# A change to a kernel

A Trainium2 kernel in raw Bass. Each change is traced through the code before it is run; then its result is given, and at the end why.

## The inputs

From the reference program:

~~~python
D_MODEL = 1024
BATCH = 1
SEQ = 1024
DEPTH = 1
D_MIX = D_MODEL
D_POOL = D_MIX // 2
POOL_WINDOWS = (2, 4, 8, 16)
N_POOL_GROUPS = len(POOL_WINDOWS)
POOL_GROUP = D_POOL // N_POOL_GROUPS
HEAD_DIM = 64
D_ATTN = D_MIX - D_POOL
N_HEADS = D_ATTN // HEAD_DIM
N_KV_HEADS = 2
GQA_GROUP = N_HEADS // N_KV_HEADS
D_KV = N_KV_HEADS * HEAD_DIM
WINDOW = 128
BLOCK = 128
IN_WIDTHS = (D_POOL, D_POOL, D_ATTN, D_KV, D_KV, D_ATTN)
D_IN = sum(IN_WIDTHS)
EPS = 1e-6
NEG_INF = -1e30
ROPE_THETA = 10000.0
RMS_EPS = 1e-6
NEG_INF_2 = -1e30
MLA_HEADS = 8
MLA_Q_RANK = 256
MLA_KV_RANK = 128
MLA_NOPE_DIM = 64
MLA_ROPE_DIM = 32
MLA_V_DIM = 64
MLA_QK_DIM = MLA_NOPE_DIM + MLA_ROPE_DIM
MLA_WIDTH = MLA_HEADS * MLA_V_DIM
Q_BLOCK = 128
DIL_CONFIGS = ((128, 1), (512, 4), (2048, 16))
DIL_GROUPS = len(DIL_CONFIGS)
DIL_HEADS_PER_GROUP = 8
DIL_HEAD_DIM = 64
DIL_HEADS = DIL_GROUPS * DIL_HEADS_PER_GROUP
DIL_QKV_WIDTH = DIL_HEADS * DIL_HEAD_DIM
IN_WIDTH = sum(IN_SPLITS)
def setup_inputs(seed=0):
    out = dict(first_inputs(seed))
    for name, value in second_inputs(seed + 1).items():
        if name != "x":
            out[name + "_2"] = value
    return out
def setup_inputs(seed=0):
    import zlib
    import numpy as np
    out = dict(_drawn_inputs(seed))
    spreads = {}
    factors = {'attn_sinks': 6.001,
     'attn_norm_g_2': 8.0,
     'b_gate_2': 8.0,
     'mla_q_norm_g_2': 8.0,
     'mla_kv_norm_g_2': 8.0,
     'w_uq_2': 2.814,
     'final_norm_g_2': 2.667}
    for name, (base, spread) in spreads.items():
        noise = np.random.default_rng([zlib.crc32(name.encode()), seed]).standard_normal(out[name].shape)
        drawn = base * np.exp(spread * noise) if base else spread * noise
        out[name] = __import__('jax').numpy.asarray(drawn.astype(out[name].dtype))
    for name, factor in factors.items():
        out[name] = (out[name] * factor).astype(out[name].dtype)
    return out
~~~

## The kernel

This version passes the check below. Parts that the changes do not touch are left out, as marked.

~~~python
from contextlib import ExitStack
import concourse.bass as bass
import numpy as np
from concourse import mybir
F32 = mybir.dt.float32
F32R = mybir.dt.float32r
I32 = mybir.dt.int32
ALU = mybir.AluOpType
ACT = mybir.ActivationFunctionType
AX_X = mybir.AxisListType.X
P = 128
S = 1024
D = 1024
KT = D // P
TT = S // P
COLS = 512
# ... lines 17 to 20 left out
HD = 64
POOL_W = (2, 4, 8, 16)
PAD = 16
G = 4
# ... lines 25 to 27 left out
MLA_R = 32
# ... lines 29 to 35 left out
Q_SCALE = float(MLA_QK) ** -0.5
# ... lines 37 to 64 left out
        "c_inv": np.ascontiguousarray(inv, np.float32),
        "c_freq": np.ascontiguousarray(np.concatenate([f32, f16])[None, :], np.float32),
        "c_ident": np.eye(P, dtype=np.float32),
    }
def hybrid_blocks_kernel(nc, x, w_in, pool_w, pool_scale, attn_sinks, w_out, norm_pre, norm_post,
                         positions, attn_norm_g, w_in_2, b_gate, q_norm_g, kv_norm_g, w_uq, w_ukv,
                         w_o_mla, w_o_dil, w_out_2, final_norm_g,
                         c_swa, c_mask, c_inv, c_freq, c_ident, out):
    ctx = ExitStack()
# ... lines 74 to 87 stand in the diff
        "masked": (("swa_masked", 16), ("d_masked", 48)),
        "row_max": (("swa_max", 16), ("d_max", 48)),
        "exponentials": (("swa_exp", 64), ("d_exp", 192)),
        "probs_transposed": (("swa_T", 16), ("d_T", 48)),
# ... lines 92 to 98 stand in the diff
    for b in range(2):
        shared[f"x_tile_in{b}"] = ((f"x_back{b}", 64), (f"x1_back{b}", 64))
        shared[f"tile_out{b}"] = ((f"x1_out{b}", 64), (f"d_store{b}", 192))
    alias = {}
    for own, users in shared.items():
        base = 0
        for name, count in users:
            alias[name] = own, base
            base += count
    def sem(name):
        name = alias.get(name, (name, 0))[0]
        if name not in sems:
            sems[name] = ctx.enter_context(nc.semaphore(name))
        return sems[name]
    def after(name, count):
        return sem(name), alias.get(name, (name, 0))[1] + count
# ... lines 115 to 118 left out
    def panel(w, c0, n=COLS):
        return [(k, n, w[:, k:k + CHUNK_K, c0:c0 + n]) for k in range(0, KT, CHUNK_K)]
    off2 = np.cumsum([0, C_Q, C_KV, MLA_R, 512, DIL_QKV, DIL_QKV, DIL_QKV, 512, D, D]).tolist()
    o_c, _, _, o_zm, o_q, o_k, o_v, o_zd, o_gm, o_gd, _ = off2
    panels = []
    index = {}
    def add(name, chunks):
        index[name] = len(panels)
# ... lines 127 to 155 left out
    x1_d = nc.dram_tensor("x1_scr", [S, D], F32, kind="Internal").ap()
# ... lines 157 to 159 left out
    g_d = nc.dram_tensor("gate_scr", [2 * D, S], F32, kind="Internal").ap()
# ... lines 161 to 171 left out
    ps = ctx.enter_context(nc.psum_tensor("ps", [P, 8, COLS], F32))
    ident = sb("ident", [P, P])
    stage = sb("w_stage", [P, STAGE, CHUNK_K, COLS])
    wh = sb("w_hi", [P, 2, KT, COLS], F32R)
    wl = sb("w_lo", [P, 2, KT, COLS], F32R)
    small = sb("small", [P, 88])
    EPS_C = small[:, 87:88]
    spare_c = small[:, 86:87]
    ssq, rstd = small[:, 0:8], small[:, 8:16]
# ... lines 181 to 186 left out
    ssq2 = small[:, 72:80]
# ... lines 188 to 201 left out
    junk = sb("x_sq", [P, D], F32, s0)
# ... lines 203 to 228 left out
    ysq = sb("y_sq", [P, D], F32, s3)
# ... lines 230 to 316 left out
    Mh, Ml = (sb(f"mergedT_{x}", [P, KT, S], F32R, b3) for x in ("hi", "lo"))
# ... lines 318 to 325 left out
    xo = sb("block_out", [P, TT, D], F32, s12)
    osq = sb("block_out_sq", [P, COLS], F32, s12)
    fin = sb("final", [P, 2, D], F32, s12)
    gfin = sb("gain_final", [P, D], F32, s12)
# ... lines 330 to 407 left out
    for u_, (g_, kind, _) in enumerate(D_UNITS):
        last_use[index[f"{kind}{g_}"]] = "d_done", u_ + 1
# ... lines 410 to 429 left out
    first_chunk = {name: chunk_end[i] - len(panels[i]) for name, i in index.items()}
    x_tok = x[0].rearrange("(t p) d -> t p d", p=P)
    @block.sync
    def _(sp):
        def head_load(h):
            Q, K = (x_[:].bitcast(F32) for x_ in (heads_q[h % 2], heads_k[h % 2]))
            nope, rope = slice(HD * h, HD * h + HD), slice(16 * h, 16 * h + 16)
# ... lines 437 to 442 left out
            if h >= 2:
                sp.wait_ge(*after("m_scored", TT * (h - 1)))
            for dst, src in moves:
                sp.dma_start(dst, src).then_inc(sem(f"head_in{h % 2}"), 16)
        def values_load():
            rows = v_d.rearrange("(t p) c -> p t c", p=P)
            for half in range(2):
                ts = slice(4 * half, 4 * half + 4)
                sp.dma_start(V2[:, ts].rearrange("p t h a c -> p t (h a c)").bitcast(F32), rows[:, ts, :]).then_inc(sem("v_in"), 16)
        for t in (1, 3):
            sp.dma_start(xt[:, t, :], x_tok[t]).then_inc(sem(f"x_in{t}"), 16)
        sp.dma_start(ident[:], c_ident).then_inc(sem("ident_in"), 16)
        for r, m, vec in vectors:
            sp.dma_start(vec_rows[r:r + m, :], vec[0].rearrange("(k p) -> k p", p=P)).then_inc(sem("vectors_in"), 16)
        n = 0
        for chunks in panels:
            for k, cols, src in chunks:
                if n == first_chunk["od"] + 2:
                    for r in range(SLOTS):
                        sp.wait_ge(*after(f"stage_out{r}", stage_total[r]))
                    sp.wait_ge(*after("dg_done", TT))
                    values_load()
                    sp.wait_ge(*after("dg_spill", 64))
                    head_load(0)
                if n == first_chunk["om"] + 2:
                    sp.wait_ge(*after("g_done", 48))
# ... lines 469 to 474 left out
                if n >= STAGE:
                    sp.wait_ge(*after("w_split", n - STAGE + 1))
                sp.dma_start(stage[:, n % STAGE, :, 0:cols], src).then_inc(sem(f"w_landed{n % STAGE}"), 16)
                n += 1
                if n == STAGE:
                    for t in range(4, TT):
                        sp.dma_start(xt[:, t, :], x_tok[t]).then_inc(sem(f"x_in{t}"), 16)
                if n == STAGE + 2:
                    with nc.allow_non_contiguous_dma(reason="vectors of one value a partition"):
                        for dst, vec in consts:
                            sp.dma_start(dst, vec).then_inc(sem("const"), 16)
                if n == STAGE + 8:
                    sp.wait_ge(*after("x_T", 16))
# ... lines 488 to 493 stand in the diff
            hi, lo = (x_[:, j, :] for x_ in dil_halves[half])
            if low:
                pool.wait_ge(*after("dil_hi", 4 * half + j + 1))
                nc.gpsimd.tensor_tensor(lo, lo.bitcast(F32), hi.bitcast(F32), ALU.subtract).then_inc(sem("dil_lo"), 1)
            else:
                pool.wait_ge(*after(f"dil_in{half}", 32))
                nc.gpsimd.tensor_scalar(hi, hi.bitcast(F32), 1.0, 0.0, ALU.mult, ALU.add).then_inc(sem("dil_hi"), 1)
        def split_high(n, parts):
            pool.wait_ge(*after(f"w_landed{n % STAGE}", 16 * (n // STAGE + 1)))
            for raw_, hi_, _ in parts:
                last = nc.gpsimd.tensor_scalar(hi_, raw_, 1.0, 0.0, ALU.mult, ALU.add)
            last.then_inc(sem("w_high"), 1)
        def split_low(n, parts, end=True):
            pool.wait_ge(*after("w_high", n + 1))
            for raw_, hi_, lo_ in parts:
                last = nc.gpsimd.tensor_tensor(lo_, raw_, hi_.bitcast(F32), ALU.subtract)
            if end:
                last.then_inc(sem("w_split"), 1)
        def m_gate(b):
# ... lines 513 to 515 left out
            nc.gpsimd.tensor_tensor(dst, dst, zm[0:HD, b % 4, :], ALU.mult).then_inc(sem("m_out"), 1)
        def zero_rows(h):
            for i, (x_, r0) in enumerate(((heads_q[h], HD + MLA_R), (heads_k[h], HD))):
# ... lines 519 to 521 left out
        def mla_loop(n, parts):
            pool.wait_ge(*after("g_done", 48))
            zero_rows(1)
            pool.wait_ge(*after("heads_zeroed", 4))
            for k in range(n_t):
                pool.wait_ge(*after("m_recip", k + 1))
                nc.gpsimd.tensor_scalar(pm[k % 2][:], pm[k % 2][:], m_sum[:, k % 8:k % 8 + 1], 0.0,
                                        ALU.mult, ALU.add).then_inc(sem("m_normed"), 1)
# ... lines 530 to 544 left out
        for p, chunks in enumerate(panels):
            if p == index["om"]:
# ... lines 547 to 553 left out
            for ci, (k, cols, src) in enumerate(chunks):
                raw = stage[:, (n + ci) % STAGE, :, 0:cols]
                hi = wh[:, p % 2, k:k + CHUNK_K, 0:cols]
                lo = wl[:, p % 2, k:k + CHUNK_K, 0:cols]
                parts = [(raw, hi, lo)]
                if p == index["q"]:
# ... lines 560 to 562 left out
                if p == index["mla"] and ci < 2:
                    parts = []
                    for i in range(CHUNK_K):
                        heads = raw[:, i].rearrange("p (h c) -> p h c", c=MLA_QK)
                        parts.append((heads[:, :, 0:HD], *(w[:, p % 2, i, 256 * ci:256 * ci + 256].rearrange("p (h c) -> p h c", c=HD)
                                                           for w in (wh, wl))))
                        for a in range(2):
                            f0, c0 = HD + 16 * a, P * a + 64 * ci
                            parts.append((heads[:, :, f0:f0 + 16], *(w[:, p % 2, 2 + i, c0:c0 + 64].rearrange("p (h f) -> p h f", f=16)
                                                                     for w in (wh, wl))))
# ... lines 573 to 587 left out
    def _(pe):
        def panel_ready(name):
            pe.wait_ge(*after("w_split", chunk_end[index[name]]))
# ... lines 591 to 594 left out
        def three_passes(acc, pairs):
            m = None
            for i, (ah, al, bh, bl) in enumerate(pairs):
                for j, (a, b) in enumerate(((ah, bh), (ah, bl), (al, bh))):
                    m = pe.matmul(acc, a, b, start=(i == 0 and j == 0),
                                  stop=(i == len(pairs) - 1 and j == 2))
            return m
# ... lines 602 to 606 left out
        def tok_unit(name, acc, hh, hl, toks, cols=COLS):
            s = index[name] % 2
            return three_passes(acc, [(toks(hh, k), toks(hl, k), wh[:, s, k, 0:cols], wl[:, s, k, 0:cols])
                                      for k in range(KT)])
        def plain_cols(m):
            return lambda w, s, k: w[:, s, k, P * m:P * m + P]
        def plain_toks(t):
            return lambda h, k: h[:, k, P * t:P * t + P]
# ... lines 615 to 849 left out
                m.then_inc(sem("g_done"), 1)
# ... lines 851 to 900 left out
        def d_proj(slot):
# ... lines 902 to 904 left out
            toks = value_tiles(g)[t][1] if kind == "v" else group_toks(g, t)
# ... lines 906 to 949 left out
        def d_values(g, i):
# ... lines 951 to 953 left out
            if i == 0:
                pe.wait_ge(*after("d_read", D_UNITS.index((g, "q", 0))))
# ... lines 956 to 998 left out
        def m_scores(i):
# ... lines 1000 to 1009 left out
            for j, (a, b) in enumerate(passes):
# ... lines 1011 to 1025 left out
        def m_values(b, part):
# ... lines 1027 to 1036 left out
            for i, (a, p) in enumerate(ops):
# ... lines 1038 to 1040 left out
        def y2_unit(u):
# ... lines 1042 to 1052 left out
            elif u >= 8:
                pe.wait_ge(*after("y2_read", u - 7))
            s = index[name] % 2
            c = P * (m_ % 4)
            for k in range(4):
# ... lines 1058 to 1063 left out
                w_hi, w_lo = (w[:, s, 4 * (m_ // 4) + k, c:c + P] for w in (wh, wl))
                for j, (a, b) in enumerate(((w_hi, h_), (w_hi, l_), (w_lo, h_))):
                    m = pe.matmul(ps[:, u % 8, :], a, b, start=(k == 0 and j == 0), stop=(k == 3 and j == 2))
            m.then_inc(sem("y2_done"), 1)
# ... lines 1068 to 1076 left out
            if 5 <= j:
                m_values((j - 5) // 2, (j - 5) % 2)
            if 2 <= j < n_t + 2:
                m_transposes(j - 2)
        for u in range(5, 4 * KT):
            y2_unit(u)
        for half, name in enumerate(("p0", "p1")):
            panel_ready(name)
            for t in range(TT):
                u = TT * half + t
# ... lines 1087 to 1093 stand in the diff
            act.dma_start(xt[:, t, :], x_tok[t]).then_inc(sem(f"x_in{t}"), 16)
        act.wait_ge(*after("zeroed", 1))
        act.activation(spare_c, EPS_C, ACT.Sqrt, scale=1.0 / D, bias=EPS_C)
        def x_root(t):
            act.wait_ge(*after(f"x_in{t}", 16))
            act.activation(junk[:], xt[:, t, :], ACT.Square, accum_out=ssq[:, t:t + 1]).then_inc(sem("x_sq"), 1)
            act.wait_ge(*after("x_sq", t + 1))
            act.activation(rstd[:, t:t + 1], ssq[:, t:t + 1], ACT.Sqrt, scale=1.0 / D, bias=EPS_C).then_inc(sem("x_root"), 1)
        def x_hi(n, k):
            act.wait_ge(*after("x_T", n * KT + k + 1))
            act.activation(hTh[:, k, COLS * n:COLS * n + COLS], ps[:, 4 + k % 4, :], ACT.Copy,
                           scale=gain_pre[:, k:k + 1]).then_inc(sem("x_hi"), 1)
        def u_evac(u):
            n, g = divmod(u, 4)
            act.wait_ge(*after("u_done", u + 1))
            act.activation(uT[:, g, PAD + COLS * n:PAD + COLS * n + COLS], ps[:, u % 4, :],
                           ACT.Copy).then_inc(sem("u_evac"), 1)
# ... lines 1111 to 1113 left out
        for k in range(KT):
            x_hi(0, k)
        for t in range(4, TT):
            x_root(t)
        for k in range(4):
            x_hi(1, k)
        for g in range(4):
            u_evac(g)
            if g % 2:
                for k in (g + 3, g + 4):
                    x_hi(1, k)
        for u in range(4, 8):
            u_evac(u)
        for u in range(8):
            act.wait_ge(*after("pg_done", u + 1))
            if u >= 2:
                act.wait_ge(*after("pg_mul", u - 1))
            act.activation(sg1[:, u % 2, :], ps[:, u % 2, :], ACT.Silu).then_inc(sem("pg_evac"), 1)
        for g in range(4):
            act.wait_ge(*after("pg_mul", 2 * g + 2))
            act.dma_start(pool_d[P * g:P * g + P, :], pmT[:, g, :]).then_inc(sem("pool_spill"), 16)
        act.wait_ge(*after("pool_spill", 64))
# ... lines 1136 to 1138 left out
        for u in range(8):
            act.wait_ge(*after("qkv_done", u + 1))
            m, n = divmod(u, HALF)
            sl = slice(COLS * n, COLS * n + COLS)
            dst = (kT[:, sl], vT[:, sl])[m] if u < 4 else qT[:, u - 4, 0:COLS]
            act.activation(dst, ps[:, u % 4, :], ACT.Copy, scale=HD ** -0.5 if u >= 4 else 1.0).then_inc(sem("qkv_evac"), 1)
            if u == 4:
                act.wait_ge(*after("v1_T", 2))
                for half in range(2):
                    act.activation(v1[:, 4 * half:4 * half + 4, :], ps[:, 4 + half, :], ACT.Copy).then_inc(sem("v1_evac"), 1)
        def fill_evac(f):
            name, n = FILL[f // 4]
            sl = slice(COLS * n, COLS * n + COLS)
            act.wait_ge(*after("fill_done", f + 1))
            if name == "q":
                act.activation(qT[:, f % 4, sl], ps[:, 6 + f % 2, :], ACT.Copy, scale=HD ** -0.5).then_inc(sem("fill_evac"), 1)
# ... lines 1155 to 1159 left out
        def swa_pT(i):
# ... lines 1161 to 1165 left out
            if nb == 1:
                act.activation(pT[:, 0:8:2, :], src[:, 0:8:2, :], ACT.Copy).then_inc(sem("swa_pT"), 1)
            else:
                act.activation(pT[:], src, ACT.Copy).then_inc(sem("swa_pT"), 1)
# ... lines 1170 to 1174 left out
        def pool_hi(u):
            n, k = divmod(u, 4)
            act.wait_ge(*after(f"pool_back{u % 2}", 16 * (u // 2 + 1)))
            act.activation(mTh[:, k, COLS * n:COLS * n + COLS], pmR[:, u % 2, :], ACT.Copy).then_inc(sem("pool_hi"), 1)
        def attn_hi(t):
            act.wait_ge(*after("swa_aT", t + 1))
            tk = slice(P * t, P * t + P)
            act.activation(mTh[:, 4:, tk], aT[:, :, tk], ACT.Copy).then_inc(sem("attn_hi"), 1)
        for i in range(steps + 4):
            if i < steps:
# ... lines 1185 to 1187 left out
                for j in range(G):
                    h = G * hh + j
                    act.activation(pr[:, i % 2, j, 0:nk], pr[:, i % 2, j, 0:nk], ACT.Exp,
                                   bias=st[:, t % 2, 0, h:h + 1], accum_out=st[:, t % 2, 1, h:h + 1]).then_inc(sem("swa_exp"), 1)
# ... lines 1192 to 1204 left out
        act.dma_start(gpost[:], norm_post[0:1, :].to_broadcast([P, D])).then_inc(sem("gpost"), 16)
# ... lines 1206 to 1213 left out
        def x1_root(t):
            if t >= 1:
                act.wait_ge(*after("x1_sq", t))
            act.wait_ge(*after("y_sq", t + 1))
            act.activation(ysq[:], x1[:, t % 2, :], ACT.Square, accum_out=ssq2[:, t:t + 1]).then_inc(sem("x1_sq"), 1)
            act.wait_ge(*after("x1_sq", t + 1))
            act.activation(ssq2[:, t:t + 1], ssq2[:, t:t + 1], ACT.Sqrt, scale=1.0 / D, bias=EPS_C).then_inc(sem("x1_root"), 1)
        def x1_hi(n):
            for k in range(KT):
                u = n * KT + k
                act.wait_ge(*after("x1_T", u + 1))
                act.activation(h2h[:, k, COLS * n:COLS * n + COLS], ps[:, Y_BANKS[u % 4] + 1, :], ACT.Copy,
                               scale=gain_2[:, k:k + 1]).then_inc(sem("x1_hi"), 1)
        x_back(0)
        x_back(1)
        for t in range(TT):
            act.wait_ge(*after("y_done", t + 1))
            if t >= 1:
                act.wait_ge(*after("y_sq", t))
            if t >= 2:
                act.wait_ge(*after("x1_sq", t - 1))
            act.activation(ysq[:].rearrange("p (b c) -> p b c", b=2), ps[:, Y_BANKS[t % 4]:Y_BANKS[t % 4] + 2, :], ACT.Square,
                           accum_out=ssq[:, t:t + 1]).then_inc(sem("y_sq"), 1)
            act.wait_ge(*after("y_sq", t + 1))
            act.activation(rstd[:, t:t + 1], ssq[:, t:t + 1], ACT.Sqrt, scale=1.0 / D, bias=EPS_C).then_inc(sem("y_root"), 1)
# ... lines 1239 to 1266 left out
                act.activation(c_sq[:, 0:w], c_sb[:, t, c0:c0 + w], ACT.Square, accum_out=c_ss[:, i, t:t + 1]).then_inc(sem("c_sqd"), 1)
# ... lines 1268 to 1322 left out
        def prep_high(x):
# ... lines 1324 to 1329 left out
            scale = 1.0
# ... lines 1331 to 1335 left out
            if kind == "c" and n < 2:
                dst, src, scale = cqh[:, n, sl], bank, gain_q[:, n:n + 1]
            elif kind == "c" and n == 2:
                dst, src, scale = ckh[:, sl], bank, gain_kv
# ... lines 1340 to 1346 left out
            else:
                dst, src = stage_half(x, 0), bank
                if kind == "n":
                    scale = Q_SCALE
# ... lines 1351 to 1380 left out
        def d_exp(g, i):
# ... lines 1382 to 1385 left out
            for j in range(G):
                h = G * hh + j
                o = osb[:, t % 2, :]
                act.activation(prd[:, i % 2, j, 0:nk], prd[:, i % 2, j, 0:nk], ACT.Exp, bias=o[:, COLS + h:COLS + h + 1],
                               accum_out=o[:, COLS + H1 + h:COLS + H1 + h + 1]).then_inc(sem("d_exp"), 1)
        def d_pT(g, i):
# ... lines 1392 to 1399 left out
            elif blocks[0][1] < P:
                w = blocks[0][1]
                act.activation(pTd[0:w, 0:8:2, :], src[0:w, 0:8:2, :], ACT.Copy)
                act.activation(pTd[:, 1:8:2, :], src[:, 1:8:2, :], ACT.Copy).then_inc(sem("d_pT"), 1)
            else:
                act.activation(pTd[:], src, ACT.Copy).then_inc(sem("d_pT"), 1)
# ... lines 1406 to 1409 left out
        for slot in range(D_SLOTS):
            done = unit_before(slot)
            if done and done[3] == "v":
# ... lines 1413 to 1418 left out
                act.activation(vd[:, t, :], ps[:, u % 2, :], ACT.Copy).then_inc(sem("d_read"), 1)
# ... lines 1420 to 1459 left out
        def zm_load(b):
# ... lines 1461 to 1463 left out
            else:
                act.wait_ge(*after("g_done", 48))
# ... lines 1466 to 1477 left out
        def m_half(b):
# ... lines 1479 to 1481 left out
            act.activation(am[0:HD, b % 4, :], ps[HD:P, 6 + b % 2, 0:256], ACT.Copy).then_inc(sem("m_half"), 1)
        for j in range(n_t + 5):
            if j >= 7 and j % 2:
                m_half((j - 7) // 2)
            if 2 <= j < n_t + 2:
# ... lines 1487 to 1489 left out
                for half in range(2):
                    act.wait_ge(*after("m_T", 2 * k + half + 1))
                    act.activation(PTh[:, (k // 2) % 2, 4 * half:4 * half + 4, P * (k % 2):P * (k % 2) + P],
                                   ps[:, 4 + half, :].rearrange("p (j c) -> p j c", c=P), ACT.Copy).then_inc(sem("m_hi"), 1)
# ... lines 1494 to 1497 left out
            if j < n_t:
                act.wait_ge(*after("m_max", j + 1))
                act.activation(pm[j % 2][:].rearrange("p (b c) -> p b c", b=2), ps[:, 2 * (j % 2):2 * (j % 2) + 2, :], ACT.Exp,
                               bias=rstd[:, j % 8:j % 8 + 1], accum_out=m_sum[:, j % 8:j % 8 + 1]).then_inc(sem("m_exp"), 1)
# ... lines 1502 to 1520 left out
        def mixer_hi(x_):
            act.wait_ge(*after(f"mixer_in{x_ % 2}", 16 * (x_ // 2 + 1)))
            act.activation(ah[:, x_, :], raw[:, x_ % 2, :], ACT.Copy).then_inc(sem("mixers_hi"), 1)
        def gates_in(u):
            o, r = divmod(u, 2 * KT)
            n, m_ = divmod(r, KT)
            if u >= 4:
                act.wait_ge(*after("y2_read", u - 3))
            r0 = D * (1 - o) + P * m_
# ... lines 1530 to 1548 left out
        for u in range(2 * KT):
            n, m_ = divmod(u, KT)
            act.wait_ge(*after("merged", u + 1))
            act.activation(Mh[:, m_, COLS * n:COLS * n + COLS], yg[:], ACT.Copy).then_inc(sem("merged_hi"), 1)
            if u + 4 < 2 * KT:
                gates_in(2 * KT + u + 4)
        out_tok = out[0].rearrange("(t p) d -> t p d", p=P)
        act.wait_ge(*after("y2_done", 4 * KT))
        act.wait_ge(*after("merged_lo", 2 * KT))
        for t in range(TT):
            act.dma_start(xo[:, t, :], x1_tok[t]).then_inc(sem(f"x1_back{t}"), 16)
        act.dma_start(gfin[:], final_norm_g.rearrange("(a d) -> a d", a=1).to_broadcast([P, D])).then_inc(sem("gfin"), 16)
# ... lines 1561 to 1567 stand in the diff
                act.wait_ge(*after("o_sq", u))
            act.activation(osq[:], xo[:, t, COLS * half:COLS * half + COLS], ACT.Square,
                           accum_out=(ssq, ssq2)[half][:, t:t + 1]).then_inc(sem("o_sq"), 1)
            if half:
                act.wait_ge(*after("o_total", t + 1))
# ... lines 1573 to 1581 stand in the diff
        def in_turn(ins):
            ins.then_inc(sem("vector_step"), 1)
            turns_taken[0] += 1
            dve.wait_ge(sem("vector_step"), turns_taken[0])
        nc.vector.memset(EPS_C, EPS).then_inc(sem("zeroed"), 1)
        for g in range(4):
            nc.vector.memset(uT[:, g, 0:PAD], 0.0)
        for t in range(TT):
            dve.wait_ge(*after("x_root", t + 1))
            nc.vector.reciprocal(rstd[:, t:t + 1], rstd[:, t:t + 1]).then_inc(sem("x_rstd"), 1)
            dve.wait_ge(*after("x_rstd", t + 1))
            nc.vector.tensor_scalar(xt[:, t, :], xt[:, t, :], rstd[:, t:t + 1], None, ALU.mult).then_inc(sem("x_scaled"), 1)
# ... lines 1594 to 1597 left out
            if t in (3, TT - 1):
                for u in range(2 * (t - 3), 2 * (t - 3) + KT):
                    k, n = u % KT, u // KT
                    sl = slice(COLS * n, COLS * n + COLS)
                    dve.wait_ge(*after("x_hi", u + 1))
                    nc.vector.scalar_tensor_tensor(hTl[:, k, sl], ps[:, 4 + u % 4, :], gain_pre[:, k:k + 1],
                                                   hTh[:, k, sl].bitcast(F32), ALU.mult, ALU.subtract).then_inc(sem("x_evac"), 1)
# ... lines 1605 to 1608 left out
        in_turn(nc.vector.tensor_scalar(sinks_n, sinks_p, -1.0, None, ALU.mult))
        dve.wait_ge(*after("pool_c", 80))
        def pool_mul(u):
            g, n = divmod(u, 2)
            sl = slice(COLS * n, COLS * n + COLS)
            dve.wait_ge(*after("mix_done", u + 1))
            nc.vector.tensor_scalar(pmT[:, g, sl], ps[:, 4 + u % 2, :], pscale[:, g:g + 1], None,
                                    ALU.mult).then_inc(sem("mix_evac"), 1)
        def pool_finish(g):
            pool_mul(2 * g)
            pool_mul(2 * g + 1)
            for n in range(HALF):
                u = 2 * g + n
                sl = slice(COLS * n, COLS * n + COLS)
                dve.wait_ge(*after("pg_evac", u + 1))
                dve.wait_ge(*after("mix_evac", u + 1))
                nc.vector.tensor_tensor(pmT[:, g, sl], pmT[:, g, sl], sg1[:, u % 2, :], ALU.mult).then_inc(sem("pg_mul"), 1)
        for g, w in enumerate(POOL_W):
            dve.wait_ge(*after("u_evac", 5 + g))
            src, d, bufs = uT[:, g, :], 1, [sA, sB]
            while d < w:
                dst = bufs[0][:]
                in_turn(nc.vector.tensor_tensor(dst[:, PAD:], src[:, PAD:], src[:, PAD - d:PAD + S - d], ALU.add))
# ... lines 1632 to 1635 left out
            in_turn(nc.vector.scalar_tensor_tensor(pooled[:, g % 2, :], src[:, PAD:], 1.0 / w, uT[:, g, PAD:],
                                                ALU.mult, ALU.subtract))
            in_turn(nc.vector.tensor_tensor(edge_t[:], src[:, PAD:2 * PAD], edge[:, g, :], ALU.mult))
            in_turn(nc.vector.tensor_tensor(pooled[:, g % 2, 0:PAD], edge_t[:], uT[:, g, PAD:2 * PAD], ALU.subtract))
# ... lines 1640 to 1647 left out
        def softmax_in(i):
            t, hh = divmod(i, HH)
            hs = slice(G * hh, G * hh + G)
# ... lines 1651 to 1663 left out
        def normalise(i):
# ... lines 1665 to 1673 left out
            nc.vector.tensor_tensor(dst, ps[:, 4, 0:256].rearrange("p (a j d) -> p a j d", a=2, d=HD),
                                    st[:, t % 2, 1, hs].rearrange("p (a j) -> p a j", a=2).unsqueeze(3).to_broadcast([P, 2, 2, HD]),
                                    ALU.mult).then_inc(sem("swa_out"), 1)
        def back(t):
# ... lines 1678 to 1680 left out
            nc.vector.tensor_tensor(dst, ps[:, 5, :].rearrange("p (j c) -> p j c", c=P), dst, ALU.mult).then_inc(sem("swa_aT"), 1)
# ... lines 1682 to 1703 left out
        def x1_scale(t):
            dve.wait_ge(*after("x1_root", t + 1))
            nc.vector.reciprocal(ssq2[:, t:t + 1], ssq2[:, t:t + 1]).then_inc(sem("x1_rstd"), 1)
            dve.wait_ge(*after("x1_rstd", t + 1))
            nc.vector.tensor_scalar(xt2[:, t, :], x1[:, t % 2, :], ssq2[:, t:t + 1], None, ALU.mult).then_inc(sem("x1_scaled"), 1)
        def x1_lo(n):
            for k in range(KT):
                u = n * KT + k
                sl = slice(COLS * n, COLS * n + COLS)
                dve.wait_ge(*after("x1_hi", u + 1))
                nc.vector.scalar_tensor_tensor(h2l[:, k, sl], ps[:, Y_BANKS[u % 4] + 1, :], gain_2[:, k:k + 1],
                                               h2h[:, k, sl].bitcast(F32), ALU.mult, ALU.subtract).then_inc(sem("x1_evac"), 1)
        for t in range(TT):
            dve.wait_ge(*after("y_root", t + 1))
            nc.vector.reciprocal(rstd[:, t:t + 1], rstd[:, t:t + 1]).then_inc(sem("y_rstd"), 1)
            dve.wait_ge(*after("y_rstd", t + 1))
            nc.vector.scalar_tensor_tensor(yn[:].rearrange("p (b c) -> p b c", b=2), ps[:, Y_BANKS[t % 4]:Y_BANKS[t % 4] + 2, :], rstd[:, t:t + 1],
                                           gpost[:].rearrange("p (b c) -> p b c", b=2), ALU.mult, ALU.mult).then_inc(sem("y_read"), 1)
            dve.wait_ge(*after("y_read", t + 1))
            dve.wait_ge(*after(f"x_back{t % 2}", 16 * (t // 2 + 1)))
            if t >= 2:
                dve.wait_ge(*after(f"x1_out{t % 2}", 16 * (t // 2)))
                dve.wait_ge(*after("x1_scaled", t - 1))
# ... lines 1727 to 1768 left out
                                        ALU.mult).then_inc(sem("c_scaled"), 1)
# ... lines 1770 to 1799 left out
        def prep_low(x):
            kind, i, n = PREP[x]
            bank = ps[:, 4 + x % 4, :]
            if kind == "t":
                dve.wait_ge(*after("prepared", x + 1))
                nc.vector.tensor_scalar((cosT, sinT)[i][:, COLS * n:COLS * n + COLS], bank, Q_SCALE, None,
                                        ALU.mult).then_inc(sem("prep_read"), 1)
# ... lines 1807 to 1809 left out
            if kind == "c" and n < 2:
                last = nc.vector.scalar_tensor_tensor(cql[:, n, sl], bank, gain_q[:, n:n + 1], cqh[:, n, sl].bitcast(F32),
                                                      ALU.mult, ALU.subtract)
            elif kind == "c" and n == 2:
                last = nc.vector.scalar_tensor_tensor(ckl[:, sl], bank, gain_kv, ckh[:, sl].bitcast(F32), ALU.mult, ALU.subtract)
            else:
                lo, hi = stage_low(x)
                if kind == "n":
                    last = nc.vector.scalar_tensor_tensor(lo, bank, Q_SCALE, hi, ALU.mult, ALU.subtract)
                elif kind == "v":
                    last = nc.vector.tensor_tensor(lo, bank.rearrange("p (h c) -> p h c", c=HD), hi, ALU.subtract)
                else:
                    last = nc.vector.tensor_tensor(lo, bank[0:MLA_R] if kind == "c" else bank, hi, ALU.subtract)
            last.then_inc(sem("prep_read"), 1)
# ... lines 1824 to 1831 left out
        def rotate(u, r, g, t):
# ... lines 1833 to 1835 left out
            nc.vector.tensor_tensor(rc[:].rearrange("p (h f) -> p h f", f=FREQS), src, cos, ALU.mult).then_inc(sem("rope_cos"), 1)
            nc.vector.tensor_tensor(rs[:].rearrange("p (h f) -> p h f", f=FREQS), src, sin, ALU.mult).then_inc(sem("d_read"), 1)
# ... lines 1838 to 1845 left out
        def d_soft(g, i):
# ... lines 1847 to 1853 left out
            for b in range(2):
                sc = ps[:, 3 + b, :].rearrange("p (j k) -> p j k", j=2)[:, :, 0:nk]
                mask = masks[:, mc:mc + nk].unsqueeze(1).to_broadcast([P, 2, nk])
                last = nc.vector.tensor_tensor(dst[:, b::2, :], sc, mask, ALU.add)
            last.then_inc(sem("d_masked"), 1)
# ... lines 1859 to 1861 left out
            c0 = COLS + G * hh
            nc.vector.tensor_reduce(osb[:, t % 2, c0:c0 + G], dst, AX_X, ALU.max, negate=True).then_inc(sem("d_max"), 1)
# ... lines 1864 to 1884 left out
        in_turn(nc.vector.tensor_tensor(joint[:], nm[0], nm[1], ALU.min))
        in_turn(nc.vector.tensor_tensor(joint[:], joint[:], nm[2], ALU.min))
# ... lines 1887 to 1889 left out
        for g in range(3):
            in_turn(nc.vector.tensor_tensor(den[g], den[g], coef[:, g], ALU.mult))
        in_turn(nc.vector.tensor_tensor(dsum[:], den[0], den[1], ALU.add))
        in_turn(nc.vector.tensor_tensor(dsum[:], dsum[:], den[2], ALU.add))
        in_turn(nc.vector.reciprocal(dsum[:], dsum[:]))
        for g in range(3):
            in_turn(nc.vector.tensor_tensor(coef[:, g], coef[:, g], dsum[:], ALU.mult))
        dve.wait_ge(*after("zd_in", 64))
        def gate(t):
            dve.wait_ge(*after("jointT", t + 1))
            nc.vector.tensor_tensor(dgT[:, :, P * t:P * t + P], ps[:, 4 + t % 2, :].rearrange("p (j c) -> p j c", c=P),
                                    zdT[:, :, P * t:P * t + P], ALU.mult).then_inc(sem("dg_done"), 1)
        for t in range(TT):
# ... lines 1903 to 1905 left out
            for g in range(3):
                nc.vector.tensor_tensor(wsum[:, g, :].rearrange("p (h d) -> p h d", d=HD),
                                        nums[:, t % 2, g, :].rearrange("p (h d) -> p h d", d=HD),
                                        coef[:, g, t, :].unsqueeze(2).to_broadcast([P, H1, HD]), ALU.mult).then_inc(sem("weighted"), 1)
            dve.wait_ge(*after("weighted", 3 * t + 3))
            in_turn(nc.vector.tensor_tensor(wsum[:, 0, :], wsum[:, 0, :], wsum[:, 1, :], ALU.add))
# ... lines 1912 to 1918 left out
        for j in range(n_t + 5):
            if 3 <= j < n_t + 3:
                k = j - 3
                for half in range(2):
                    dve.wait_ge(*after("m_hi", 2 * k + half + 1))
                    dst = (slice(None), (k // 2) % 2, slice(4 * half, 4 * half + 4), slice(P * (k % 2), P * (k % 2) + P))
                    nc.vector.tensor_tensor(PTl[dst], ps[:, 4 + half, :].rearrange("p (j c) -> p j c", c=P),
                                            PTh[dst].bitcast(F32), ALU.subtract).then_inc(sem("m_lo"), 1)
            if 1 <= j <= n_t:
                k = j - 1
                dve.wait_ge(*after("m_exp", k + 1))
                total = m_sum[:, k % 8:k % 8 + 1]
                nc.vector.reciprocal(total, total).then_inc(sem("m_recip"), 1)
            if j >= 7 and j % 2:
                m_add((j - 7) // 2)
            if j < n_t:
# ... lines 1935 to 1937 left out
                nc.vector.tensor_reduce(rstd[:, j % 8:j % 8 + 1], ps[:, 2 * (j % 2):2 * (j % 2) + 2, :].rearrange("p b c -> p (b c)"),
# ... lines 1939 to 1943 left out
        for u in range(4 * KT):
            o, r = divmod(u, 2 * KT)
            n, m_ = divmod(r, KT)
            sl = slice(COLS * n, COLS * n + COLS)
            dve.wait_ge(*after("y2_done", u + 1))
            dve.wait_ge(*after(f"gates_in{u % 4}", 16 * (u // 4 + 1)))
            if o == 0:
                nc.vector.tensor_tensor(yd[:, m_, sl], ps[:, u % 8, :], gg[:, u % 4, :], ALU.mult).then_inc(sem("y2_read"), 1)
                if u in (1, 3, 5, 7):
                    mixer_lo(u // 2)
                continue
            if r == 0:
                dve.wait_ge(*after("y2_read", 2 * KT))
            if r >= 1:
                dve.wait_ge(*after("merged_lo", r))
            nc.vector.tensor_tensor(yg[:], ps[:, u % 8, :], gg[:, u % 4, :], ALU.mult).then_inc(sem("y2_read"), 1)
            dve.wait_ge(*after("y2_read", u + 1))
# ... lines 1961 to 1967 stand in the diff
            dve.wait_ge(*after(f"x1_back{t}", 16))
            nc.vector.tensor_tensor(xo[:, t, sl], ps[:, u % 8, :], xo[:, t, sl], ALU.add).then_inc(sem("o_read"), 1)
            if half:
                dve.wait_ge(*after("o_sq", u + 1))
                nc.vector.tensor_tensor(rstd[:, t:t + 1], ssq[:, t:t + 1], ssq2[:, t:t + 1], ALU.add).then_inc(sem("o_total"), 1)
                dve.wait_ge(*after("o_root", t + 1))
                nc.vector.reciprocal(rstd[:, t:t + 1], rstd[:, t:t + 1]).then_inc(sem("o_rstd"), 1)
                dve.wait_ge(*after("o_rstd", t + 1))
                if t == 0:
                    dve.wait_ge(*after("gfin", 16))
# ... lines 1978 to 1983 stand in the diff
        "w_o_mla_2", "w_o_dil_2", "w_out_2", "final_norm_g_2"]
def kernel(**inputs):
    import concourse.bacc as bacc
    from concourse.bass_utils import run_bass_kernel_spmd
    nc = bacc.Bacc("TRN2", target_bir_lowering=False, num_devices=1)
    arrays, args = {}, []
    for name in _INS:
        arrays[f"in_{name}"] = np.ascontiguousarray(inputs[name])
    arrays.update(constants())
    for name, a in arrays.items():
        args.append(nc.dram_tensor(name, a.shape, mybir.dt.from_np(a.dtype), kind="ExternalInput").ap())
    out = nc.dram_tensor("out_0", (1, S, D), F32, kind="ExternalOutput").ap()
# ... lines 1996 to 1998 left out
~~~

## The check

Each version is built for the chip and then run in the instruction-level simulator with its race detector on. The run must end, and the outputs must be finite and agree with the reference within bounds. A version can fail by a data race, a semaphore race, a deadlock, NaN or inf, wrong values, a read of memory that it has not written, or a refusal by the build. The simulator fills memory that was never written with NaN and refuses most reads of bytes that still belong to an earlier tile.

## Change 1, to the kernel above

~~~diff
--- before.py
+++ after.py
@@ -74,14 +74,14 @@
     sems = {}
     shared = {
         "product_done": (("u_done", 8), ("pg_done", 8), ("qkv_done", 8), ("fill_done", 12), ("y_done", TT),
-                         ("c_done", TT), ("g_done", 48), ("y2_done", 4 * KT), ("o_done", 2 * TT)),
+                         ("c_done", TT), ("g_done", 48), ("y2_done", 4 * KT), ("o_done", 2 * TT + 1)),
         "product_copied": (("u_evac", 8), ("pg_evac", 8), ("qkv_evac", 8), ("fill_evac", 12), ("c_evac", TT), ("g_evac", 48)),
-        "product_used": (("pg_mul", 8), ("y_read", TT), ("y2_read", 4 * KT), ("o_read", 2 * TT)),
+        "product_used": (("pg_mul", 8), ("y_read", TT), ("y2_read", 4 * KT), ("o_read", 2 * TT + 1)),
         "input_transposed": (("x_T", 16), ("x1_T", 16)),
-        "input_high": (("x_hi", 16), ("x1_hi", 16)),
+        "input_high": (("x_hi", 16), ("x1_hi", 16), ("last_scaled", 1)),
         "input_split": (("x_evac", 16), ("x1_evac", 16)),
-        "rows_scaled": (("x_scaled", TT), ("x1_scaled", TT), ("c_scaled", 2 * TT)),
-        "squared": (("x_sq", TT), ("y_sq", TT), ("c_sqd", 2 * TT), ("o_sq", 2 * TT)),
+        "rows_scaled": (("x_scaled", TT), ("x1_scaled", TT), ("c_scaled", 2 * TT), ("last_gained", 3)),
+        "squared": (("x_sq", TT), ("y_sq", TT), ("c_sqd", 2 * TT), ("o_sq", 2 * TT + 1)),
         "rooted": (("x_root", TT), ("y_root", TT), ("c_root", 2), ("o_root", TT)),
         "inverted": (("x_rstd", TT), ("y_rstd", TT), ("o_rstd", TT)),
         "scored": (("swa_scored", 16), ("d_scored", 48)),
@@ -92,7 +92,7 @@
         "probs_copied": (("swa_pT", 16), ("d_pT", 48)),
         "values_summed": (("swa_valued", 16), ("d_valued", 48)),
         "values_copied": (("swa_out", 16), ("d_out", 48)),
-        "pool_in_out": (("pool_c", 80), ("pool_spill", 64)),
+        "pool_in_out": (("pool_c", 80), ("pool_spill", 64), ("last_out", 32)),
     }
     for t in range(TT):
         shared[f"rows_in{t}"] = ((f"x_in{t}", 16),)
@@ -488,6 +488,8 @@
                     sp.dma_start(pool_wt[:], pool_w[0].rearrange("g c d -> c g d")).then_inc(sem("pool_c"), 16)
                     for g in range(4):
                         sp.dma_start(edge[:, g, :], c_inv[g:g + 1, :].to_broadcast([P, PAD])).then_inc(sem("pool_c"), 16)
+        sp.wait_ge(*after("final", TT))
+        sp.dma_start(out[0, P * (TT - 1):, COLS:], fin[:, 1, COLS:]).then_inc(sem("last_out"), 16)
     @block.gpsimd
     def _(pool):
         def dil_split(half, j, low):
@@ -1087,7 +1089,13 @@
                 if t in (0, 4) and half == 0:
                     pe.wait_ge(*after("merged_lo", 2 * t + 8))
                 pe.wait_ge(*(after("o_read", u - 7) if u >= 8 else after("y2_read", 4 * KT - 7 + u)))
-                tok_unit(name, ps[:, u % 8, :], Mh, Ml, plain_toks(t)).then_inc(sem("o_done"), 1)
+                if u < 2 * TT - 1:
+                    tok_unit(name, ps[:, u % 8, :], Mh, Ml, plain_toks(t)).then_inc(sem("o_done"), 1)
+                    continue
+                s, toks = index[name] % 2, plain_toks(t)
+                for c in (slice(0, COLS // 2), slice(COLS // 2, COLS)):
+                    three_passes(ps[:, u % 8, c], [(toks(Mh, k), toks(Ml, k), wh[:, s, k, c], wl[:, s, k, c])
+                                                   for k in range(KT)]).then_inc(sem("o_done"), 1)
     @block.scalar
     def _(act):
         for t in (0, 2):
@@ -1561,7 +1569,7 @@
         def out_store(t):
             act.wait_ge(*after("final", t + 1))
             act.dma_start(out_tok[t], fin[:, t % 2, :]).then_inc(sem(f"out_stored{t % 2}"), 16)
-        for u in range(2 * TT):
+        for u in range(2 * TT - 1):
             half, t = divmod(u, TT)
             act.wait_ge(*after("o_read", u + 1))
             if u >= 1:
@@ -1573,9 +1581,24 @@
                 act.activation(rstd[:, t:t + 1], rstd[:, t:t + 1], ACT.Sqrt, scale=1.0 / D, bias=EPS_C).then_inc(sem("o_root"), 1)
                 if t >= 1:
                     out_store(t - 1)
-        out_store(TT - 1)
-        for b in range(2):
-            act.wait_ge(*after(f"out_stored{b}", 16 * TT // 2))
+        last, total = TT - 1, rstd[:, TT - 1:]
+        for i, acc in enumerate((ssq2[:, last:], spare_c)):
+            act.wait_ge(*after("o_read", 2 * TT + i))
+            act.wait_ge(*after("o_sq", 2 * TT - 1 + i))
+            act.activation(osq[:, 0:COLS // 2], xo[:, last, COLS + COLS // 2 * i:COLS + COLS // 2 * (i + 1)], ACT.Square,
+                           accum_out=acc).then_inc(sem("o_sq"), 1)
+            if i == 0:
+                out_store(last - 1)
+        act.wait_ge(*after("o_total", TT))
+        act.activation(total, total, ACT.Sqrt, scale=1.0 / D, bias=EPS_C).then_inc(sem("o_root"), 1)
+        act.wait_ge(*after("o_rstd", TT))
+        act.wait_ge(*after("last_gained", 3))
+        act.activation(fin[:, 1, 0:COLS], fin[:, 1, 0:COLS], ACT.Copy, scale=total).then_inc(sem("last_scaled"), 1)
+        act.wait_ge(*after("last_scaled", 1))
+        act.dma_start(out_tok[last][:, 0:COLS], fin[:, 1, 0:COLS]).then_inc(sem("last_out"), 16)
+        act.wait_ge(*after("out_stored0", 16 * TT // 2))
+        act.wait_ge(*after("out_stored1", 16 * (TT // 2 - 1)))
+        act.wait_ge(*after("last_out", 32))
     @block.vector
     def _(dve):
         turns_taken = [0]
@@ -1961,7 +1984,7 @@
             nc.vector.tensor_tensor(yg[:], yg[:], yd[:, m_, sl], ALU.add).then_inc(sem("merged"), 1)
             dve.wait_ge(*after("merged_hi", r + 1))
             nc.vector.tensor_tensor(Ml[:, m_, sl], yg[:], Mh[:, m_, sl].bitcast(F32), ALU.subtract).then_inc(sem("merged_lo"), 1)
-        for u in range(2 * TT):
+        for u in range(2 * TT - 1):
             half, t = divmod(u, TT)
             sl = slice(COLS * half, COLS * half + COLS)
             dve.wait_ge(*after("o_done", u + 1))
@@ -1978,6 +2001,29 @@
                 if t >= 2:
                     dve.wait_ge(*after(f"out_stored{t % 2}", 16 * (t // 2)))
                 nc.vector.scalar_tensor_tensor(fin[:, t % 2, :], xo[:, t, :], rstd[:, t:t + 1], gfin[:], ALU.mult, ALU.mult).then_inc(sem("final"), 1)
+        last, total = TT - 1, rstd[:, TT - 1:]
+        def last_gain(c0, c1):
+            nc.vector.tensor_tensor(fin[:, 1, c0:c1], xo[:, last, c0:c1], gfin[:, c0:c1], ALU.mult).then_inc(sem("last_gained"), 1)
+        dve.wait_ge(*after("out_stored1", 16 * (TT // 2 - 1)))
+        last_gain(0, COLS)
+        for i in range(2):
+            c0 = COLS // 2 * i
+            c1 = c0 + COLS // 2
+            dve.wait_ge(*after("o_done", 2 * TT + i))
+            nc.vector.tensor_tensor(xo[:, last, COLS + c0:COLS + c1], ps[:, (2 * TT - 1) % 8, c0:c1], xo[:, last, COLS + c0:COLS + c1],
+                                    ALU.add).then_inc(sem("o_read"), 1)
+            dve.wait_ge(*after("o_read", 2 * TT + i))
+            last_gain(COLS + c0, COLS + c1)
+            dve.wait_ge(*after("o_sq", 2 * TT + i))
+            if i == 0:
+                in_turn(nc.vector.tensor_tensor(total, ssq[:, last:], ssq2[:, last:], ALU.add))
+            else:
+                nc.vector.tensor_tensor(total, total, spare_c, ALU.add).then_inc(sem("o_total"), 1)
+        dve.wait_ge(*after("o_root", TT))
+        nc.vector.reciprocal(total, total).then_inc(sem("o_rstd"), 1)
+        dve.wait_ge(*after("o_rstd", TT))
+        dve.wait_ge(*after("last_gained", 3))
+        nc.vector.tensor_scalar(fin[:, 1, COLS:], fin[:, 1, COLS:], total, None, ALU.mult).then_inc(sem("final"), 1)
     ctx.close()
 _INS = ["x", "w_in", "pool_w", "pool_scale", "attn_sinks", "w_out", "norm_pre", "norm_post", "positions_2",
         "attn_norm_g_2", "w_in_2", "b_gate_2", "mla_q_norm_g_2", "mla_kv_norm_g_2", "w_uq_2", "w_ukv_2",
~~~

### Trace

1. The hunks in order.
- `shared`: `o_done`, `o_read`, `o_sq` grow to 17; new aliases `last_scaled` (1, on `input_high`), `last_gained` (3, on `rows_scaled`), `last_out` (32, on `pool_in_out`).
- Sync: waits `final` 8, stores `fin[:, 1, 512:]` to `out[0, 896:, 512:]`, increments `last_out`.
- PE: unit u = 15 becomes two groups, `ps[:, 7, 0:256]` and `ps[:, 7, 256:512]`, each incrementing `o_done`.
- Scalar loop: ends at u = 14.
- Scalar tail: two half squares into `osq[:, 0:256]` with sums in `ssq2[:, 7:]` and `spare_c`, `out_store(6)`, Sqrt, scaling and store of `fin[:, 1, 0:512]`, new final waits.
- Vector loop: ends at u = 14.
- Vector tail: three `last_gain` products into `fin[:, 1]`, two adds out of bank 7, sums into `rstd[:, 7:]`, reciprocal, scaling of `fin[:, 1, 512:]`.

2. Alias bases. Each grown or new name stands last in its tuple, so no earlier base moves. `last_scaled` has base 16 + 16 = 32. `last_gained` has base 8 + 8 + 16 = 32. `last_out` has base 80 + 64 = 144. `o_done` has base 8 + 8 + 8 + 12 + 8 + 8 + 48 + 32 = 132, so its tail counts 16 and 17 are raw values 148 and 149. The incrementing engine stays the same per semaphore: ScalarE for `input_high` and `squared`, VectorE for `rows_scaled` and `product_used`. For `pool_in_out`, `act.wait_ge(*after("pool_spill", 64))` has seen 144 long before the tail. Two DMAs then increment `last_out`, and the only wait is for the full 32, so no partial count is consumed.

3. PE tail, run by hand. For u = 15: half = 1, t = 7, bank 15 % 8 = 7. The wait before it is `after("o_read", u - 7)`, count 8, which is VectorE's read of bank 7 for u = 7. That frees the bank for the first group. Units 0 to 14 bring `o_done` to 15. Then:
`for c in (slice(0, COLS // 2), slice(COLS // 2, COLS)):`
`three_passes(ps[:, u % 8, c], ...).then_inc(sem("o_done"), 1)`
Group one is 8 × 3 = 24 matmuls into bytes 0 to 1023 of bank 7, all 128 partitions, and ends with `o_done` = 16. Group two is 24 matmuls into bytes 1024 to 2047 of the same bank and ends with 17. The loop holds no wait between the groups.

4. Does the second `start` damage the first group? `three_passes` sets `start` on the first matmul of each call. The Trainium skill, page "PSUM — Partial Sum Buffer", states that this flag clears the written-bits of the whole bank on the quadrants written but leaves the data, and that matmuls start and complete in program order. Group one has finished accumulating when group two starts, and nothing adds to columns 0 to 255 afterwards. The values survive.

5. Who reads bank 7, and when? Vector tail, i = 0:
`dve.wait_ge(*after("o_done", 2 * TT + i))`
`nc.vector.tensor_tensor(xo[:, last, COLS + c0:COLS + c1], ps[:, (2 * TT - 1) % 8, c0:c1], ...)`
The wait is for count 16, and the read covers `ps[:, 7, 0:256]`. Count 16 arrives at the end of group one, exactly when group two begins writing `ps[:, 7, 256:512]`. Is the read ordered after group two? That needs count 17, which only trip i = 1 awaits. The earlier VectorE waits include `out_stored1` 48, `out_stored0` 48 at u = 14 and the `o_done`, `o_sq`, `o_root`, `o_rstd` counts of u ≤ 14; these depend on units up to 14, and none of the earlier waits depends on count 17. Is group two ordered after the read? PE's last wait is `o_read` 8, while this read produces `o_read` 16. Neither direction is ordered. `ps` is `[P, 8, COLS]` fp32, so one index of dim 1 is 2 KiB, one bank. The same page of the Trainium skill states that a TensorE write and a VectorE read on one bank × quadrant collide even at disjoint columns, and that guarding goes by bank, not by address. Both accesses span all four quadrants. This is an unordered PSUM bank conflict, present whatever the timing.

6. Trip i = 1 waits for count 17 and reads columns 256 to 511 after PE's last write; that read is ordered.

7. Scalar tail against VectorE. `o_read` is 15 after the loop, so counts 16 and 17 match the two adds. For i = 0 ScalarE waits `o_read` 16 and `o_sq` 15, squares `xo[:, 7, 512:768]` and makes `o_sq` 16. For i = 1 it waits 17 and 16, squares `xo[:, 7, 768:1024]` and makes 17. The `o_sq` waits order the rewrites of `osq`. VectorE reads `ssq2[:, 7:]` after `o_sq` 16 and `spare_c` after 17; `ssq[:, 7:]` was written at u = 7. `spare_c` was first written by ScalarE's opening Sqrt, and ScalarE has waited on its own later completions since. `in_turn` orders the first sum before the second.

8. Is there a cycle? VectorE's tail opens on `out_stored1` 48, the stores of t = 1, 3, 5. In the shortened loop `out_store(t - 1)` runs for t = 1 to 6, so `out_store(5)` is issued at u = 14 after `final` 6, given at VectorE's u = 13. `out_store(6)` needs `final` 7 from VectorE's u = 14, which waits `out_stored0` 48 (stores 0, 2, 4, issued by u = 13). `o_total`, `o_root`, `o_rstd` each stand at 7 after the loops and reach 8 once in the tail. `final` reaches 8 at the last `tensor_scalar`. The closing waits ask `out_stored0` 64 (stores 0, 2, 4, 6), `out_stored1` 48 and `last_out` 32, and each count is produced.

9. `fin[:, 1]`. Its old content, tile 5, is stored before `last_gain(0, COLS)` by the wait on 48. That product reads `xo[:, 7, 0:512]`, written at u = 7 by VectorE, which has since waited on `o_sq` counts that follow ScalarE's wait on that write; `gfin` was awaited at t = 0. The other two products follow `o_read` 16 and 17. ScalarE scales columns 0 to 511 after `o_rstd` 8 and `last_gained` 3, and stores them after `last_scaled` 1. VectorE scales columns 512 to 1023 after the same two waits, and Sync stores them after `final` 8. The halves are disjoint SBUF bytes and disjoint output columns.

10. Legality and values. Each new VectorE add has one PSUM input; the matmul outputs are 256 fp32 columns inside one bank; the DMA shapes are [128, 512] on both sides. The sum of squares is 512 + 256 + 256 columns. The product (xo · gain) · rstd differs from (xo · rstd) · gain only by rounding. No buffer is added.

11. Weighing. Counts, aliases, SBUF ordering and values close, and no printed line points to a build refusal or a hang. One fault stands: VectorE's read of `ps[:, 7, 0:256]` at `o_done` 16 against the 24 matmuls into `ps[:, 7, 256:512]`, with no semaphore either way. The bytes are disjoint, so the remaining doubt is whether the detector judges PSUM by bank; the check names a bank conflict as a data race. The forecast is a data race on bank 7 at the end of the kernel.

Verdict before the run: it fails with a data race (chance of passing: 7 in 100).

### Result

The version failed with a data race.

~~~text
PsumBankConflict: PSUM bank conflict (core 0): DVE READ(ps) and the earlier PE WRITE(ps) both use PSUM bank 7, partitions 0-31, and nothing orders them: the earlier instruction is PE instruction #8249 and engine DVE is only synchronized with PE instructions through #8225.
Prior Instruction I-10802 :  PE Matmult out=[dt.float32@ps_set+3840:[[4096, 128], [1, 256]]] in=[dt.float32r@w_hi_set+7936:[[8192, 128], [1, 256]], dt.float32r@mergedT_lo_set+8064:[[8192, 128], [1, 128]]] start_tensor_calc=False stop_tensor_calc=True tile_size=(128, 128) tile_position=(0, 0)  update:S[product_done]++1
Current Instruction I-15959 : DVE TensorTensor wait:S[product_done]>=148 out=[dt.float32@block_out_set+7680:[[8192, 128], [1, 256]]] in=[dt.float32@ps_set+3584:[[4096, 128], [1, 256]], dt.float32@block_out_set+7680:[[8192, 128], [1, 256]]] op=AluOpType.add  update:S[product_used]++1
~~~

## Trying a fix

Step 5 found it. Prior PE write `ps_set+3840` is bank 7, column 256; current DVE read `ps_set+3584` is column 0. `product_done` 148 is `o_done` 16; PE #8249 lies 24 matmuls past #8225. The second group needs another, already-read bank; bank 0 keeps both halves overlapping.

~~~diff
--- before.py
+++ after.py
@@ -1094,6 +1094,7 @@
                     continue
                 s, toks = index[name] % 2, plain_toks(t)
-                for c in (slice(0, COLS // 2), slice(COLS // 2, COLS)):
-                    three_passes(ps[:, u % 8, c], [(toks(Mh, k), toks(Ml, k), wh[:, s, k, c], wl[:, s, k, c])
+                for i, c in enumerate((slice(0, COLS // 2), slice(COLS // 2, COLS))):
+                    pe.wait_ge(*after("o_read", u - 7 + i))
+                    three_passes(ps[:, (u + i) % 8, c], [(toks(Mh, k), toks(Ml, k), wh[:, s, k, c], wl[:, s, k, c])
                                                    for k in range(KT)]).then_inc(sem("o_done"), 1)
     @block.scalar
@@ -2011,5 +2012,5 @@
             c1 = c0 + COLS // 2
             dve.wait_ge(*after("o_done", 2 * TT + i))
-            nc.vector.tensor_tensor(xo[:, last, COLS + c0:COLS + c1], ps[:, (2 * TT - 1) % 8, c0:c1], xo[:, last, COLS + c0:COLS + c1],
+            nc.vector.tensor_tensor(xo[:, last, COLS + c0:COLS + c1], ps[:, (2 * TT - 1 + i) % 8, c0:c1], xo[:, last, COLS + c0:COLS + c1],
                                     ALU.add).then_inc(sem("o_read"), 1)
             dve.wait_ge(*after("o_read", 2 * TT + i))
~~~

The first group stays in bank 7 and the second moves to bank 0. PE now waits for `o_read` 9, VectorE's read of unit 8 in bank 0, which depends on nothing in the tail, so no cycle appears. VectorE reads bank 0 only at `o_done` 17. No count or allocation changes. The remaining risk is a second race in the tail's `fin`, `rstd` or shared semaphores that the first message hid; the trace closes those orders. Chance of passing: 90 in 100.

The patched version passed the check.

The run confirms that nothing else in the tail trips the check; the patched version was not run on a chip. The patch cures the fault: each group has its own bank, and PE waits for the bank's last reader. It keeps the early read. "needs another" bank is too strong, since waiting for `o_done` 17 would also order the read, without that overlap. "only at `o_done` 17" is true of the tail: VectorE also reads bank 0 at `o_done` 9.

## Why change 1 failed

The deciding rule comes from the message and from the Trainium skill, page "PSUM — Partial Sum Buffer": two engines on one bank and quadrant must be ordered even at disjoint columns. Before the change, one `o_done` increment ended the whole bank's unit, so the read followed every write. A chip could be harmed (not run): that page reports a collision error and mostly wrong read data when the accesses overlap.

The trace in hindsight. Step 5 decided it, and steps 2 and 3 gave the base and the group length that the message bears out. One clause of step 11 is false: the printed check does not name a bank conflict, and only the result shows that it counts as a data race. The result settles the doubt of step 11: between two engines the detector judges PSUM by bank and quadrant, not by bytes. No second fault was named, and the patched version, which differs only in the bank choice and the PE waits, supports steps 7 to 10 in the simulator. Step 2 took the incrementing engine of `c_scaled` from a line printed without its start; the `c_sqd` line shows `act.activation`.

To carry over. When a matmul output is split into column halves, each with its own completion increment, so that VectorE or ScalarE can read the first half early, check that the early read and the second half's writes do not meet unordered in one PSUM bank and quadrant. Either put the second half in another bank, with PE waiting for that bank's previous reader, or order the read and those writes with a semaphore wait, in either direction, which gives up their overlap.
